# A change to a kernel

A Trainium2 kernel in Tile. Each change is traced through the code before it is run; then its result is given, and at the end why.

## The reference

~~~python
import jax, jax.numpy as jnp
from jax import lax
import numpy as np
D_MODEL = 1024
BATCH = 1
SEQ = 1024
DEPTH = 1
D_RNN = D_MODEL
RG_HEADS = 4
RG_BLOCK = D_RNN // RG_HEADS
RG_C = 8.0
CONV4_WIDTH = 4
D_CONV = D_MODEL
CONV3_WIDTH = 3
D_FF = ((8 * D_MODEL + 3 * 256 - 1) // (3 * 256)) * 256
PLE_DIM = 256
EPS = 1e-6
IN_SPLITS = (D_RNN, D_RNN, D_CONV, D_CONV, D_CONV, D_MODEL, D_MODEL)
W_IN = sum(IN_SPLITS)
IN_OFFSETS = tuple(int(v) for v in np.cumsum(IN_SPLITS)[:-1])
kernel_name = "hybrid_rglru_shortconv_block"
def rmsnorm(x, g):
    xf = x.astype(jnp.float32)
    y = xf * lax.rsqrt(jnp.mean(xf * xf, axis=-1, keepdims=True) + EPS)
    return (y * g.astype(jnp.float32)).astype(x.dtype)
def causal_depthwise_conv(x, w):
    k_w = w.shape[0]
    t = x.shape[1]
    xp = jnp.pad(x, ((0, 0), (k_w - 1, 0), (0, 0)))
    y = xp[:, 0:t] * w[0]
    for k in range(1, k_w):
        y = y + xp[:, k:k + t] * w[k]
    return y
def block_diag_linear(x, w, b):
    bsz, t, _ = x.shape
    xh = x.reshape(bsz, t, RG_HEADS, RG_BLOCK)
    y = jnp.einsum("bthi,hij->bthj", xh, w) + b
    return y.reshape(bsz, t, RG_HEADS * RG_BLOCK)
def rg_lru(x, w_r, b_r, w_i, b_i, lam):
    r = jax.nn.sigmoid(block_diag_linear(x, w_r, b_r).astype(jnp.float32))
    i = jax.nn.sigmoid(block_diag_linear(x, w_i, b_i).astype(jnp.float32))
    log_a = -RG_C * r * jax.nn.softplus(-lam.astype(jnp.float32))
    a = jnp.exp(log_a)
    mult = jnp.sqrt(-jnp.expm1(2.0 * log_a))
    u = mult * (i * x.astype(jnp.float32))
    def step(h, au):
        a_t, u_t = au
        h = a_t * h + u_t
        return h, h
    h0 = jnp.zeros((x.shape[0], x.shape[2]), jnp.float32)
    _, hs = lax.scan(step, h0, (jnp.swapaxes(a, 0, 1), jnp.swapaxes(u, 0, 1)))
    return jnp.swapaxes(hs, 0, 1).astype(x.dtype)
def hybrid_layer(x, p_i, g_mix, w_in, conv4_w, conv4_b, w_rg_r, b_rg_r, w_rg_i, b_rg_i,
                 lru_lambda, conv3_w, w_out, g_ffn, w_gate_up, w_down, g_ple, w_ple_gate, w_ple):
    h = rmsnorm(x, g_mix)
    z = h @ w_in
    rnn_x, rnn_y, conv_b, conv_c, conv_x, gate_rnn, gate_conv = jnp.split(z, IN_OFFSETS, axis=-1)
    rnn_x = causal_depthwise_conv(rnn_x, conv4_w) + conv4_b
    y_rnn = jax.nn.gelu(rnn_y) * rg_lru(rnn_x, w_rg_r, b_rg_r, w_rg_i, b_rg_i, lru_lambda)
    y_conv = conv_b * causal_depthwise_conv(conv_c * conv_x, conv3_w)
    merged = jax.nn.sigmoid(gate_rnn) * y_rnn + jax.nn.sigmoid(gate_conv) * y_conv
    x = x + merged @ w_out
    h = rmsnorm(x, g_ffn)
    g, u = jnp.split(h @ w_gate_up, 2, axis=-1)
    x = x + (jax.nn.silu(g) * u) @ w_down
    gate = jax.nn.sigmoid(rmsnorm(x, g_ple) @ w_ple_gate)
    x = x + gate * (p_i @ w_ple)
    return x
def setup_inputs(seed: int = 0) -> dict:
    key = jax.random.key(seed)
    ks = jax.random.split(key, 20)
    def nrm(k, shape, fan_in):
        return jax.random.normal(k, shape, jnp.float32) * (fan_in ** -0.5)
    def gain(k, shape):
        return 1.0 + 0.05 * jax.random.normal(k, shape, jnp.float32)
    def bias(k, shape):
        return 0.02 * jax.random.normal(k, shape, jnp.float32)
    x = jax.random.normal(ks[0], (BATCH, SEQ, D_MODEL), jnp.float32)
    p = jax.random.normal(ks[1], (DEPTH, BATCH, SEQ, PLE_DIM), jnp.float32)
    g_mix = gain(ks[2], (DEPTH, D_MODEL))
    w_in = nrm(ks[3], (DEPTH, D_MODEL, W_IN), D_MODEL)
    conv4_w = nrm(ks[4], (DEPTH, CONV4_WIDTH, D_RNN), CONV4_WIDTH)
    conv4_b = bias(ks[5], (DEPTH, D_RNN))
    w_rg_r = nrm(ks[6], (DEPTH, RG_HEADS, RG_BLOCK, RG_BLOCK), RG_BLOCK)
    b_rg_r = bias(ks[7], (DEPTH, RG_HEADS, RG_BLOCK))
    w_rg_i = nrm(ks[8], (DEPTH, RG_HEADS, RG_BLOCK, RG_BLOCK), RG_BLOCK)
    b_rg_i = bias(ks[9], (DEPTH, RG_HEADS, RG_BLOCK))
    a_c = jax.random.uniform(ks[10], (DEPTH, D_RNN), jnp.float32, minval=0.9, maxval=0.999)
    a0 = a_c ** (1.0 / RG_C)
    lru_lambda = jnp.log(a0) - jnp.log1p(-a0)
    conv3_w = nrm(ks[11], (DEPTH, CONV3_WIDTH, D_CONV), CONV3_WIDTH)
    w_out = nrm(ks[12], (DEPTH, D_MODEL, D_MODEL), D_MODEL)
    g_ffn = gain(ks[13], (DEPTH, D_MODEL))
    w_gate_up = nrm(ks[14], (DEPTH, D_MODEL, 2 * D_FF), D_MODEL)
    w_down = nrm(ks[15], (DEPTH, D_FF, D_MODEL), D_FF)
    g_ple = gain(ks[16], (DEPTH, D_MODEL))
    w_ple_gate = nrm(ks[17], (DEPTH, D_MODEL, D_MODEL), D_MODEL)
    w_ple = nrm(ks[18], (DEPTH, PLE_DIM, D_MODEL), PLE_DIM)
    g_final = gain(ks[19], (D_MODEL,))
    return {"x": x, "p": p, "g_mix": g_mix, "w_in": w_in, "conv4_w": conv4_w,
            "conv4_b": conv4_b, "w_rg_r": w_rg_r, "b_rg_r": b_rg_r, "w_rg_i": w_rg_i,
            "b_rg_i": b_rg_i, "lru_lambda": lru_lambda, "conv3_w": conv3_w, "w_out": w_out,
            "g_ffn": g_ffn, "w_gate_up": w_gate_up, "w_down": w_down, "g_ple": g_ple,
            "w_ple_gate": w_ple_gate, "w_ple": w_ple, "g_final": g_final}
def reference(x, p, g_mix, w_in, conv4_w, conv4_b, w_rg_r, b_rg_r, w_rg_i, b_rg_i,
              lru_lambda, conv3_w, w_out, g_ffn, w_gate_up, w_down, g_ple, w_ple_gate,
              w_ple, g_final):
    for i in range(DEPTH):
        x = hybrid_layer(x, p[i], g_mix[i], w_in[i], conv4_w[i], conv4_b[i], w_rg_r[i],
                         b_rg_r[i], w_rg_i[i], b_rg_i[i], lru_lambda[i], conv3_w[i], w_out[i],
                         g_ffn[i], w_gate_up[i], w_down[i], g_ple[i], w_ple_gate[i], w_ple[i])
    return rmsnorm(x, g_final)
_drawn_inputs = setup_inputs
def setup_inputs(seed=0):
    import zlib
    import numpy as np
    out = dict(_drawn_inputs(seed))
    spreads = {}
    factors = {'b_rg_r': 62.554, 'b_rg_i': 38.711, 'g_ple': 7.587}
    for name, (base, spread) in spreads.items():
        noise = np.random.default_rng([zlib.crc32(name.encode()), seed]).standard_normal(out[name].shape)
        drawn = base * np.exp(spread * noise) if base else spread * noise
        out[name] = __import__('jax').numpy.asarray(drawn.astype(out[name].dtype))
    for name, factor in factors.items():
        out[name] = (out[name] * factor).astype(out[name].dtype)
    return out
~~~

## The kernel

This version passes the check below. Parts that the changes do not touch are left out, as marked.

~~~python
from contextlib import ExitStack, nullcontext
import numpy as np
import concourse.bass as bass
import concourse.tile as tile
from concourse import mybir
from concourse.masks import make_identity
from concourse._compat import with_exitstack
F32 = mybir.dt.float32
F32R = mybir.dt.float32r
BF16 = mybir.dt.bfloat16
AF = mybir.ActivationFunctionType
ALU = mybir.AluOpType
P = 128
T = 1024
D = 1024
H = 512
DFF = 2816
NF = DFF // P
EPS = 1e-6
LEAD = 4
C_W4, C_B4, C_BR, C_BI, C_LAM, C_W3, C_GM, C_GF, C_GP, NCST = 0, 32, 40, 48, 56, 64, 88, 96, 104, 112
RX, RY, CB, CC, CX, GR, GC = range(7)
# ... lines 23 to 25 left out
def kernel_body(ctx, tc, x, pT, w_in, w_gu, w_rg, w_out, w_down, w_pg, w_ple, cst, g_fin, out):
    nc = tc.nc
    def pool(st, name, bufs):
        return st.enter_context(tc.tile_pool(name=name, bufs=bufs, reuse_waits="tile"))
    cp = ctx.enter_context(tc.tile_pool(name="cp", bufs=1))
    ops = ctx.enter_context(tc.tile_pool(name="ops", bufs=7))
    sm = ctx.enter_context(tc.tile_pool(name="sm", bufs=2))
    pp = ctx.enter_context(tc.tile_pool(name="pp", bufs=8, space=bass.MemoryType.PSUM))
    m_d = tc.dram_tile([D, T], F32, name="m_d")
    act_d = tc.dram_tile([DFF, T], F32, name="act_d")
# ... lines 36 to 38 left out
    def bank(name):
        return pp.tile([P, H], F32, tag="ps", name=name)
    def sooner(n):
        return tc.high_priority(offset=n) if n else nullcontext()
    ident = cp.tile([P, P], F32, name="ident")
    make_identity(nc, ident)
    cs = cp.tile([P, NCST], F32, name="cs")
    negc = cp.tile([P, 8], F32, name="negc")
    posc = cp.tile([P, 8], F32, name="posc")
    def col(c):
        return cs[:, c:c + 1]
    def split(hi, lo, src):
        nc.scalar.copy(hi, src)
        nc.vector.tensor_sub(lo, src, hi.bitcast(F32))
    def op_of(pieces, name):
        t = ops.tile([P, 2, 4, H], F32R, tag="op", name=name)
        k = 0
        for q in pieces:
            n = q.shape[1]
            split(t[:, 0, k:k + n], t[:, 1, k:k + n], q)
            k += n
        return t
    def each(fn, out, a, b):
        for o, i, j in zip(out, a, b):
            fn(o, i, j)
        return out
    add, sub = nc.vector.tensor_add, nc.vector.tensor_sub
    def halves(t, nk=4):
        return [t[:, 0:2], t[:, 2:nk]]
    def mm(ps, lhs, rhs, first, last, start):
        for n, (i, j) in enumerate(((1, 0), (0, 1), (0, 0))):
            nc.tensor.matmul(ps, lhs(i), rhs(j), start=start and first and n == 0,
                             stop=last and n == 2, skip_group_check=not start)
    def squares(ss, n, piece, jp):
        junk = jp.tile([P, D], BF16, tag="junk", name="junk", bufs=1)
        nc.scalar.activation(junk[:, :piece.shape[1]], piece, AF.Square, accum_out=ss[:, n:n + 1])
    def rstd(ss, nb):
        parts = ss.shape[1] // nb
        v = sm.tile([P, nb], F32, name="rv")
        if parts == 2:
            add(v, ss[:, 0:nb], ss[:, nb:2 * nb])
            ss = v
        nc.vector.tensor_scalar(out=v, in0=ss, scalar1=1.0 / D, scalar2=EPS, op0=ALU.mult, op1=ALU.add)
        s = sm.tile([P, nb], F32, name="rs")
        nc.scalar.sqrt(s, v)
        y = sm.tile([P, nb], F32, name="ry")
        nc.vector.reciprocal(y, s)
        t = sm.tile([P, nb], F32, name="rt")
        nc.vector.tensor_mul(t, y, y)
        nc.vector.tensor_mul(t, t, v)
        nc.vector.tensor_scalar(out=t, in0=t, scalar1=-0.5, scalar2=1.5, op0=ALU.mult, op1=ALU.add)
        z = sm.tile([P, nb], F32, name="rz")
        nc.vector.tensor_mul(z, y, t)
        return z
    def norm_half(xt, ss, gc, piece, spread):
        y = rstd(ss, 4)
        for b in range(4):
            if spread:
                nc.vector.tensor_scalar_mul(xt[b], xt[b], y[:, b:b + 1])
            else:
                nc.scalar.activation(xt[b], xt[b], AF.Copy, scale=y[:, b:b + 1])
        quarters = []
        for kh in range(2):
            q = [piece(), piece()]
            for k in range(4):
                kk = 4 * kh + k
                ps = bank("tp")
                for b in range(4):
                    nc.tensor.transpose(ps[:, b * P:(b + 1) * P], xt[b][:, kk * P:(kk + 1) * P], ident)
                dst = q[k // 2][:, k % 2]
                if spread and k % 2:
                    nc.vector.tensor_scalar_mul(dst, ps, col(gc + kk))
                else:
                    nc.scalar.activation(dst, ps, AF.Copy, scale=col(gc + kk))
            quarters.append(q)
        return quarters
    def right_operands(r11, r21, half1):
        o = [op_of(r11, "b11"), op_of(r21, "b21")]
        r12, r22 = half1()
        o.append(op_of(each(sub, r11, r12, r11), "t1"))
        o.append(op_of(each(sub, r11, r22, r11), "t2"))
        o.append(op_of(r22, "b22"))
# ... lines 121 to 204 stand in the diff
                ps = bank("Z")
            elif i == 5:
# ... lines 207 to 213 stand in the diff
            if i == 1:
                s1[q] = keep(ps, "s1")
            elif i == 2:
                take(q)(0, 0, ps, s1.pop(q))
            elif i == 5:
                p5[q] = keep(ps, "p5")
            elif i == 6:
                u2[q] = keep(ps, "u2")
            elif i == 3:
                take(q)(0, 1, ps, u2.pop(q))
            elif i == 7:
                take(q)(1, 1, ps, p5.pop(q))
            else:
# ... lines 227 to 232 stand in the diff
                return op_of(a[0, 0], "a11"), op_of(b[0, 0], "b11")
            if i == 2:
                return op_of(a[0, 1], "a12"), op_of(b[1, 0], "b21")
            if i == 5:
                each(add, s1, a[1, 0], a[1, 1])
                each(sub, b[0, 0], b[0, 1], b[0, 0])
                return op_of(s1, "s1"), op_of(b[0, 0], "t1")
            if i == 6:
                each(sub, a[1, 0], a[0, 0], a[1, 0])
                each(sub, a[0, 0], s1, a[0, 0])
                each(sub, b[0, 0], b[1, 1], b[0, 0])
                return op_of(a[0, 0], "s2"), op_of(b[0, 0], "t2")
            if i == 3:
                each(sub, a[0, 1], a[0, 1], a[0, 0])
                return op_of(a[0, 1], "s4"), op_of(b[1, 1], "b22")
            if i == 7:
                each(sub, b[0, 1], b[1, 1], b[0, 1])
                return op_of(a[1, 0], "s3"), op_of(b[0, 1], "t3")
            each(sub, b[1, 0], b[1, 0], b[0, 0])
            return op_of(a[1, 1], "a22"), op_of(b[1, 0], "t4")
        order = (1, 2, 5, 6, 3, 7, 4)
        gives = {1: (0, 0), 2: (0, 0), 5: (1, 1), 6: (0, 1), 3: (0, 1), 7: (1, 1), 4: (1, 0)}
        queue = [prep(1), prep(2)]
        X = [bank("X") for _ in range(4)]
        Y = None
        for n, i in enumerate(order):
            ao, bo = queue.pop(0)
            if 0 < n < 5:
                queue.append(prep(order[n + 2]))
            if i == 2:
                banks = [bank("Z") for _ in range(4)]
            elif i == 5:
                banks = Y = [bank("Y") for _ in range(4)]
            else:
                banks = Y if i == 3 else X
            for tb in range(4):
                for k in range(nk):
                    mm(banks[tb], lambda s: ao[:, s, k, tb * P:(tb + 1) * P], lambda s: bo[:, s, k, :],
                       k == 0, k == nk - 1, i in (1, 2, 5))
                with tc.high_priority(offset=100):
                    acc(gives[i][0] * 4 + tb, gives[i][1], banks[tb])
            after(i)
            if i == 1:
                mid()
                queue.append(prep(5))
    def load(pieces, src, r0, c0):
        for q in pieces:
            n = q.shape[1]
            nc.sync.dma_start(out=q, in_=src[r0:r0 + n * P, c0:c0 + H].rearrange("(k p) t -> p k t", p=P))
            r0 += n * P
    class Frame:
        def __init__(self, st, name, nq):
            self.pq = pool(st, name + "q", nq)
            self.pb = pool(st, name + "b", 4)
            self.pa = pool(st, name + "a", 4)
            self.pr = pool(st, name + "r", 4)
            self.pj = pool(st, name + "j", 1)
        def q(self, name, nk=4):
            return halves(self.pq.tile([P, 4, H], F32, tag="q", name=name), nk)
        def xs(self, name="xt"):
            return [(self.pa if b < 4 else self.pb).tile([P, D], F32, tag="x", name=name) for b in range(8)]
        def r(self):
            return self.pr.tile([P, 2, H], F32, tag="r", name="r")
        def r_late(self):
            return self.pa.tile([P, 2, H], F32, tag="x", name="r_late")
    def x_pieces():
        for half, dh in ((0, 0), (1, 1), (0, 1), (1, 0)):
            for b in range(4 * half, 4 * half + 4):
                yield b, dh
    def load_x(src, xt, part=None):
        for b, dh in x_pieces():
            nc.sync.dma_start(out=xt[b][:, dh * H:(dh + 1) * H], in_=src[b * P:(b + 1) * P, dh * H:(dh + 1) * H])
    def stats():
        return [sm.tile([P, 8], F32, name="ss") for _ in range(2)]
    def residual(xt, ss, fr, last, store):
        def acc(b, dh, ps):
            piece = xt[b][:, dh * H:(dh + 1) * H]
            add(piece, ps, piece)
        def after(i):
            if not last:
                return
            half, dh = {3: (0, 1), 7: (1, 1), 4: (1, 0)}.get(i, (None, None))
            if half is None:
                return
            if i == 3:
                for b in range(4):
                    squares(ss[0], b, xt[b][:, 0:H], fr.pj)
                    nc.sync.dma_start(out=store[b * P:(b + 1) * P, 0:H], in_=xt[b][:, 0:H])
            for b in range(4 * half, 4 * half + 4):
                piece = xt[b][:, dh * H:(dh + 1) * H]
# ... lines 323 to 332 stand in the diff
        nc.vector.memset(warm, 1.0)
        nc.scalar.sqrt(warm, warm)
        prow, wple = fr.q("prow"), fr.q("wple")
        pl, wl = (ops.tile([P, 2, 4, H], F32R, tag="op", name=n) for n in ("o_p", "o_wple"))
        for h in range(2):
            for t, o, src in ((prow, pl, pT), (wple, wl, w_ple)):
                nc.sync.dma_start(out=t[h], in_=src[:, h * H:(h + 1) * H].rearrange("(k p) t -> p k t", p=P))
                split(o[:, 0, 2 * h:2 * h + 2], o[:, 1, 2 * h:2 * h + 2], t[h])
        xt = fr.xs()
        for b in range(8):
            nc.sync.dma_start(out=xt[b], in_=x[b * P:(b + 1) * P, :])
            if b == 0:
                nc.sync.dma_start(out=cs, in_=cst)
        ss = stats()
        def ple(dh):
            for tb in range(8):
                ps = bank("ple")
                c = (tb % 4) * P
                for k in range(2):
                    mm(ps, lambda s: pl[:, s, 2 * (tb // 4) + k, c:c + P], lambda s: wl[:, s, 2 * dh + k, :],
                       k == 0, k == 1, True)
                t = fr.pj.tile([P, H], F32, tag="peo", name="peo", bufs=2)
                nc.scalar.copy(t, ps)
                nc.sync.dma_start(out=pe_d[tb * P:(tb + 1) * P, dh * H:(dh + 1) * H], in_=t)
        ple(0)
        for b in range(4):
            squares(ss[0], b, xt[b], fr.pj)
        r11, r21 = norm_half(xt[0:4], ss[0][:, 0:4], C_GM, fr.r, True)
        ple(1)
        def half1():
            for b in range(4):
                squares(ss[1], b, xt[4 + b], fr.pj)
            return norm_half(xt[4:8], ss[1][:, 0:4], C_GM, fr.r_late, True)
# ... lines 366 to 373 stand in the diff
            return zp.tile([P, H + 4], F32, tag="z", name=name)
        def ttile(name):
            return tp.tile([P, H], F32, tag="t", name=name)
        def gathered(dst, psum, sb):
            with tc.high_priority(offset=400):
                if sb is None:
                    nc.scalar.copy(dst, psum)
                else:
                    add(dst, psum, sb)
        def halo(sec, h, blk, width):
            a, b = store[sec, h, blk, 0], store[sec, h, blk, 1]
            nc.vector.memset(a[:, 4 - width:4], 0.0)
            nc.vector.tensor_copy(b[:, 4 - width:4], a[:, H + 4 - width:H + 4])
        def both(sec, h, blk):
            return (sec, h, blk, 0) in store and (sec, h, blk, 1) in store
# ... lines 389 to 403 stand in the diff
                    xr, t = store.pop((RX, h, blk, half)), xc[blk]
# ... lines 405 to 447 stand in the diff
                    r = gates[blk, 0]
                    nc.vector.scalar_tensor_tensor(out=r, in0=squared[blk], scalar=1.0, in1=r,
                                                   op0=ALU.add, op1=ALU.mult)
                yield
                for blk in range(2):
                    nc.scalar.sqrt(gates[blk, 0], gates[blk, 0])
                yield
                for blk in range(2):
                    nc.vector.tensor_mul(xc[blk], xc[blk], gates[blk, 0])
                    hs = ztile("hs")[:, 0:H]
                    nc.vector.tensor_tensor_scan(out=hs, data0=a[blk], data1=xc[blk],
                                                 initial=0.0 if half == 0 else prev[blk][:, H - 1:H],
                                                 op0=ALU.mult, op1=ALU.add)
                    prev[blk] = hs
                    store["h", h, blk, half] = hs
                yield
        lam = cs[:, C_LAM:C_LAM + 8]
        def tiny(name):
            return sm.tile([P, 8], F32, name=name, bufs=1)
        neg, e, s, q, w = tiny("neg"), tiny("e"), tiny("s"), tiny("q"), tiny("w")
        nc.vector.tensor_scalar_mul(neg, lam, -1.0)
        nc.vector.tensor_tensor(out=w, in0=neg, in1=lam, op=ALU.max)
        nc.scalar.activation(e, w, AF.Exp, scale=-1.0)
        nc.vector.tensor_scalar_add(q, e, 2.0)
        nc.vector.reciprocal(q, q)
        nc.vector.tensor_mul(s, e, q)
        nc.vector.tensor_mul(q, s, s)
        nc.vector.memset(w, 1.0 / 19)
        for n in (17, 15, 13, 11, 9, 7, 5, 3, 1):
            nc.vector.tensor_mul(w, w, q)
            nc.vector.tensor_scalar_add(w, w, 1.0 / n)
        nc.vector.tensor_mul(w, w, s)
        nc.vector.tensor_scalar_mul(w, w, 2.0)
        nc.vector.tensor_scalar_max(neg, neg, 0.0)
# ... lines 482 to 498 stand in the diff
            return store[key]
        def gate_v(h, blk, half):
            key = h, blk, half
            if ("v", *key) not in store:
                return
            v = store["v", *key]
            for sec in (CB, GC):
                if (sec, *key) in store:
                    nc.vector.tensor_mul(v, v, store.pop((sec, *key)))
        def taker(h, sec):
            def take(blk, half, psum, sb):
                key = (h, blk, half)
                if sec in (RX, CC):
                    t = store[sec, *key] = ztile("z")
                    gathered(t[:, 4:H + 4], psum, sb)
                    if sec == RX and both(RX, h, blk):
                        halo(RX, h, blk, 3)
                        if both(RX, h, 1 - blk):
                            work.append(recurrence(h))
                    return
                t = ztile("z")[:, 0:H]
                fn = {RY: AF.Gelu_apprx_tanh, GR: AF.Sigmoid, GC: AF.Sigmoid}.get(sec)
                if fn is not None and sb is None:
                    nc.scalar.activation(t, psum, fn)
                else:
                    gathered(t, psum, sb)
                    if fn is not None:
                        later(1, lambda: nc.scalar.activation(t, t, fn))
                later(2 if fn is not None else 1, lambda: use(t, *key))
            def use(t, *key):
                h, blk, half = key
                if sec == CX:
                    c = store.pop((CC, *key))
                    nc.vector.tensor_mul(c[:, 4:H + 4], c[:, 4:H + 4], t)
                    store[CX, *key] = c
                    if both(CX, h, blk):
                        halo(CX, h, blk, 2)
                        later(1, lambda: conv3(h, blk, 0))
                        later(2, lambda: conv3(h, blk, 1))
                elif sec in (CB, GC):
                    store[sec, *key] = t
                    gate_v(*key)
                elif sec == GR:
                    hs = need(("h", *key))
                    store["g", *key] = t
                    nc.vector.tensor_mul(t, t, hs)
                else:
                    v = store.pop(("v", *key))
                    nc.vector.tensor_mul(t, t, store.pop(("g", *key)))
                    add(v, v, t)
                    r0 = (2 * h + blk) * P
                    nc.sync.dma_start(out=m_d[r0:r0 + P, half * H:(half + 1) * H], in_=v)
            return take
        def conv3(h, blk, half):
            c = 2 * h + blk
            s = store.pop((CX, h, blk, half))
            v = ztile("v")[:, 0:H]
            nc.scalar.activation(v, s[:, 4:H + 4], AF.Copy, scale=col(C_W3 + 16 + c))
            def rest():
                for k in (1, 0):
                    nc.vector.scalar_tensor_tensor(out=v, in0=s[:, k + 2:k + 2 + H], scalar=col(C_W3 + 8 * k + c),
                                                   in1=v, op0=ALU.mult, op1=ALU.add)
                store["v", h, blk, half] = v
# ... lines 562 to 569 stand in the diff
    with ExitStack() as st:
        fr = Frame(st, "p2", 5)
        r1 = raw_pair("a11b11")
        a = {(0, 0): halves(r1[:, 0])}
        b = {(0, 0): halves(r1[:, 1])}
        with tc.issue_after(loaded):
            load(a[0, 0], m_d, 0, 0)
            load(b[0, 0], w_out, 0, 0)
        a[0, 1], b[1, 0] = fr.q("a12"), fr.q("b21")
        load(a[0, 1], m_d, H, 0)
        load(b[1, 0], w_out, H, 0)
        xt = fr.xs()
        bc = raw_pair("bc")
        b[0, 1], b[1, 1] = halves(bc[:, 0]), halves(bc[:, 1])
        with tc.issue_after(loaded):
            load(b[0, 1], w_out, 0, H)
        a[1, 0], a[1, 1] = fr.q("a21"), fr.q("a22")
        load(a[1, 0], m_d, 0, H)
        load(a[1, 1], m_d, H, H)
        load_x(x, xt)
        load(b[1, 1], w_out, H, H)
        ss = stats()
        acc, after = residual(xt, ss, fr, True, x2_d)
        q_r = []
        def after2(i):
            after(i)
            if i == 3:
                q_r.extend(norm_half(xt[0:4], ss[0], C_GF, fr.r, False))
        outer(a, b, fr.q("s1"), 4, acc, after2)
        hops = right_operands(*q_r, lambda: norm_half(xt[4:8], ss[1], C_GF, fr.r_late, True))
    with ExitStack() as st:
# ... lines 601 to 606 stand in the diff
                if sb is not None:
                    t = ap.tile([P, H], F32, tag="a", name="a")
                    with tc.high_priority(offset=400):
# ... lines 610 to 622 stand in the diff
        r1 = raw_pair("a11b11")
        qs = [fr.q(n) for n in ("a12", "b21", "a21", "a22", "s1")]
        bc = raw_pair("bc")
        xt = fr.xs()
        ss = stats()
        q_r = []
        for n, (f0, nk) in enumerate(chunks):
            k = [[q[0], q[1][:, 0:nk - 2]] for q in qs]
            a = {(0, 0): halves(r1[:, 0], nk), (0, 1): k[0], (1, 0): k[2], (1, 1): k[3]}
            b = {(0, 0): halves(r1[:, 1], nk), (1, 0): k[1], (0, 1): halves(bc[:, 0], nk), (1, 1): halves(bc[:, 1], nk)}
            r0, rh = f0 * P, nk * P
            with tc.issue_after(loaded):
                load(a[0, 0], act_d, r0, 0)
                load(b[0, 0], w_down, r0, 0)
            load(a[0, 1], act_d, r0 + rh, 0)
            load(b[1, 0], w_down, r0 + rh, 0)
            with tc.issue_after(loaded):
                load(b[0, 1], w_down, r0, H)
            load(a[1, 0], act_d, r0, H)
            load(a[1, 1], act_d, r0 + rh, H)
            if n == 0:
                load_x(x2_d, xt)
            load(b[1, 1], w_down, r0 + rh, H)
            acc, after = residual(xt, ss, fr, n == 2, x3_d)
            def after4(i):
                after(i)
                if n == 2 and i == 3:
                    q_r.extend(norm_half(xt[0:4], ss[0], C_GP, fr.r, False))
            outer(a, b, k[4], nk, acc, after4)
        raws = {(j, dh): fr.q("b") for dh in range(2) for j in range(2)}
        right = {}
        for dh in range(2):
            for j in range(2):
                load(raws[j, dh], w_pg, j * H, dh * H)
        def op_b(dh):
            for j in range(2):
                right[j, dh] = op_of(raws[j, dh], "b")
        def op_in_x(pieces, name):
            t = [[fr.pa.tile([P, 2, H], F32R, tag="x", name=name) for _ in range(2)] for _ in range(2)]
            for n, q in enumerate(pieces):
                split(t[0][n], t[1][n], q)
            return lambda s, k: t[s][k // 2][:, k % 2]
        def op_a(quarters):
            o = [op_of(quarters[0], "a")]
            return [lambda s, k: o[0][:, s, k], op_in_x(quarters[1], "a")]
        gf = fr.pj.tile([P, D], F32, tag="gf", name="gf")
        nc.sync.dma_start(out=gf, in_=g_fin)
        fin, fss = {}, {}
        def gate(b, dh, left):
            ps = bank("pg")
            c = (b % 4) * P
            for n, (i, j) in enumerate(((1, 0), (0, 1), (0, 0))):
                for k in range(8):
                    nc.tensor.matmul(ps, left[k // 4](i, k % 4)[:, c:c + P], right[k // 4, dh][:, j, k % 4, :],
                                     start=n + k == 0, stop=n == 2 and k == 7)
            if b not in fin:
                t = fin[b] = fr.pq.tile([P, 2, D], F32, tag="q", name="fin")
                nc.sync.dma_start(out=t[:, 0], in_=x3_d[b * P:(b + 1) * P, :])
                nc.sync.dma_start(out=t[:, 1], in_=pe_d[b * P:(b + 1) * P, :])
                fss[b] = sm.tile([P, 2], F32, name="fss", bufs=4)
            cols = slice(dh * H, (dh + 1) * H)
            xr, pr = fin[b][:, 0, cols], fin[b][:, 1, cols]
            nc.scalar.activation(ps, ps, AF.Sigmoid)
            nc.vector.tensor_mul(pr, ps, pr)
            add(xr, xr, pr)
            squares(fss[b], dh, xr, fr.pj)
            if dh == 0:
                return
            y = rstd(fss[b], 1)
            xr = fin[b][:, 0]
            nc.vector.scalar_tensor_tensor(out=xr, in0=xr, scalar=y, in1=gf, op0=ALU.mult, op1=ALU.mult)
            nc.sync.dma_start(out=out[b * P:(b + 1) * P, :], in_=xr)
        left0 = op_a(q_r)
        op_b(0)
        for b in range(2):
            gate(b, 0, left0)
        op_b(1)
        late = [p for n in ("r12", "r22") for p in fr.q(n)]
        q_late = norm_half(xt[4:8], ss[1], C_GP, lambda: late.pop(0), True)
        for b in range(2, 4):
            gate(b, 0, left0)
        left1 = [op_of(q_late[0], "a"), op_of(q_late[1], "a")]
        left1 = [lambda s, k, o=o: o[:, s, k] for o in left1]
        for b in range(4):
            gate(b, 1, left0)
        for b in range(4, 8):
            for dh in range(2):
                gate(b, dh, left1)
# ... lines 711 to 716 left out
def _arrays(x, p, g_mix, w_in, conv4_w, conv4_b, w_rg_r, b_rg_r, w_rg_i, b_rg_i, lru_lambda, conv3_w, w_out,
# ... lines 718 to 720 left out
    gu = n(w_gate_up)[0].reshape(D, 2, NF, P).transpose(0, 2, 1, 3)
    rg = np.stack([n(w_rg_r)[0], n(w_rg_i)[0]])
    return {
# ... lines 724 to 726 left out
        "w_gu": _pair_rows(gu),
        "w_rg": c(rg.reshape(2, 4, 2, P, 256).transpose(1, 3, 0, 2, 4)),
# ... lines 729 to 750 left out
~~~

## The check

Each version is built for the chip and then run in the instruction-level simulator with its race detector on. The run must end, and the outputs must be finite and agree with the reference within bounds. A version can fail by a data race, a semaphore race, a deadlock, NaN or inf, wrong values, a read of memory that it has not written, or a refusal by the build. The simulator fills memory that was never written with NaN and refuses most reads of bytes that still belong to an earlier tile. Tile gives a tile its slot at its first write; tiles of one tag take their slots in the order in which the code first writes them, while other ready work may be reordered; a deadlock over slots is found when the kernel is built. The race detector takes semaphore waits and drains, with what follows from them, as order. Queue order serves between TensorE's matmuls and transposes, except in the row-tile case below; on another engine it does not order a compute instruction's write after an earlier compute instruction's read, whatever the distance. It also counts as data races, when nothing orders them, two engines on one PSUM bank and 32-partition quadrant, reads included; two matmuls from different row tiles of one tiling mode into one bank and quadrant; and two Pool instructions in which different Q7 cores both read or both write the same 16 partitions, the cores being counted from each operand's start partition. A wait on an engine's compute instruction covers its earlier compute instructions. Most reads of SBUF or PSUM bytes last written under another tensor's name are refused, padding included.

## Change 1, to the kernel above

~~~diff
--- before.py
+++ after.py
@@ -121,84 +121,65 @@
         o.append(op_of(each(sub, r12, r22, r12), "t3"))
         o.append(op_of(each(sub, r21, r21, r11), "t4"))
         return o
-    def stream(st, srcs, hops, take, pump=lambda: None, ahead=4, early=0):
-        wp, wr, ev, ws, wq = st
-        made = [0]
-        made_of = [0, 0, 0]
+    def stream_pools(st):
+        return {n: pool(st, n, bufs) for n, bufs in (("w1", 5), ("w2", 4), ("wp", 5), ("ev", 4), ("ws", 2), ("wq", 2))}
+    def stream(pools, srcs, hops, take, pump=lambda: None, ahead=3, early=0):
         n_pairs = len(srcs)
-        seq = []
-        for q in range(min(LEAD, n_pairs)):
-            seq += [(q, 1), (q, 2)]
+        order = (1, 2, 6, 5, 7, 3, 4)
+        lead = min(LEAD, n_pairs)
+        seq = [(q, i) for q in range(lead) for i in (1, 2)]
+        slots = []
         for q in range(n_pairs):
-            nxt = [(q + 1, i) for i in (1, 2)] if LEAD <= q + 1 < n_pairs else []
-            main = [(q, 5), (q, 6), (q, 3), (q, 7)]
-            if q and seq[-1] == (q - 1, 4) and q < LEAD:
-                seq[-1:] = [main[0], (q - 1, 4)]
-                main = main[1:]
-            seq += main + nxt[:1] + [(q, 4)] + nxt[1:]
-        raws, dma = {}, [None]
-        def raw(q, blk):
-            if (q, blk) not in raws:
-                t = wr.tile([P, 8, P], F32, tag="wr", name="raw")
-                dma[0] = nc.sync.dma_start(out=t, in_=srcs[q][blk])
-                raws[q, blk] = t[:, 0:4], t[:, 4:8]
-            return raws[q, blk]
-        def tmp(fn, a, b, name):
-            t = ws.tile([P, 4, P], F32, tag="ws", name=name)
-            fn(t, a, b)
-            return t
-        sums = {}
+            base = 5 * q if q < lead else 5 * (lead - 1) + 7 * (q - lead + 1)
+            slots += [(base + 2 * n, q, i) for n, i in enumerate(order) if n > 1 or q >= lead]
+        seq += [(q, i) for _, q, i in sorted(slots)]
+        parts, dma = {}, [None]
+        def part(q, i, j):
+            if (q, i, j) not in parts:
+                t = pools["w%d" % i].tile([P, 4, P], F32, tag="w", name="part")
+                dma[0] = nc.sync.dma_start(out=t, in_=srcs[q][i - 1][:, 4 * (j - 1):4 * j])
+                parts[q, i, j] = t
+            return parts[q, i, j]
         def source(q, i):
-            if i == 1:
-                s = raw(q, 0)[0]
-            elif i == 2:
-                s = raw(q, 0)[1]
-                if q < LEAD:
-                    del raws[q, 0]
-            elif i == 5:
-                (a11, a12), (a21, a22) = raw(q, 0), raw(q, 1)
-                s = tmp(add, a21, a22, "s1")
-                sums[q, 6] = tmp(sub, s, a11, "s2")
-            elif i == 6:
-                s = sums[q, 6]
-                (a11, a12), (a21, a22) = raw(q, 0), raw(q, 1)
-                sums[q, 3] = tmp(sub, a12, s, "s4")
-            elif i == 3:
-                s = sums[q, 3]
-            elif i == 7:
-                s = tmp(sub, raw(q, 0)[0], raw(q, 1)[0], "s3")
-            else:
-                s = raw(q, 1)[1]
-            return (s,)
+            if i < 3:
+                s = part(q, 1, i)
+                if q < lead:
+                    del parts[q, 1, i]
+                return (s,)
+            if i == 6:
+                a11, a12, a21, a22 = (part(q, *ij) for ij in ((1, 1), (1, 2), (2, 1), (2, 2)))
+                s1 = parts[q, 0, 0] = pools["ws"].tile([P, 4, P], F32, tag="ws", name="s1")
+                add(s1, a21, a22)
+                sub(a21, a11, a21)
+                sub(a11, s1, a11)
+                sub(a12, a12, a11)
+            return (parts.pop((q, *{6: (1, 1), 5: (0, 0), 7: (2, 1), 3: (1, 2), 4: (2, 2)}[i])),)
         def high(s):
-            made[0] += 1
-            t = (wq if made[0] % 7 == 0 else wp).tile([P, 2, 4, P], F32R, tag="wop", name="wop")
+            t = pools["wq" if len(ready[2]) % 7 > 4 else "wp"].tile([P, 2, 4, P], F32R, tag="wop", name="wop")
             nc.scalar.copy(t[:, 0], s)
             return t, s
         def low(t, s):
             sub(t[:, 1], s, t[:, 0].bitcast(F32))
             return t
-        steps = [(source, ahead + 2), (high, ahead + 1), (low, ahead)]
         ready = [list(seq), [], [], []]
         def advance(n):
-            for j, (fn, lead) in enumerate(steps):
-                k = made_of[j]
-                while k < min(n + lead, len(seq)):
-                    with sooner(150 if k < 2 * LEAD else 0):
+            for j, (fn, by) in reversed(list(enumerate(((source, 2), (high, 1), (low, 0))))):
+                k = n + ahead + by
+                if 0 <= k < len(seq):
+                    with sooner(150 if k < 2 * lead else 0):
                         ready[j + 1].append(fn(*ready[j][k]))
-                    k += 1
-                made_of[j] = k
         def keep(ps, name):
-            t = ev.tile([P, H], F32, tag="ev", name=name)
+            t = pools["ev"].tile([P, H], F32, tag="ev", name=name)
             with tc.high_priority(offset=400):
                 nc.scalar.copy(t, ps)
             return t
-        order = (1, 2, 5, 6, 3, 7, 4)
-        advance(0)
+        right = dict(zip((1, 2, 5, 6, 3, 7, 4), hops))
+        for n in range(-ahead - 2, 0):
+            advance(n)
         X, Y, s1, p5, u2 = {}, {}, {}, {}, {}
         for n, (q, i) in enumerate(seq):
+            advance(n)
             w = ready[3][n]
-            advance(n + 1)
             if i == 1:
                 ps = X[q] = bank("X")
             elif i == 2:
@@ -207,7 +188,7 @@
                 ps = Y[q] = bank("Y")
             else:
                 ps = (Y if i == 3 else X)[q]
-            r = hops[order.index(i)]
+            r = right[i]
             with sooner(150 if n < early else 0):
                 for k in range(4):
                     mm(ps, lambda s: w[:, s, k, :], lambda s: r[:, s, k, :], k == 0, k == 3, i in (1, 2, 5))
@@ -227,6 +208,25 @@
                 take(q)(1, 0, ps, None)
             pump()
         return dma[0].ins
+    def deferred(work=()):
+        due, count = [], [0]
+        def later(n, fn):
+            if n:
+                due.append((count[0] + n, fn))
+            else:
+                fn()
+        def pump():
+            count[0] += 1
+            now = [fn for n, fn in due if n <= count[0]]
+            due[:] = [(n, fn) for n, fn in due if n > count[0]]
+            for fn in now:
+                fn()
+            if work and next(work[0], False) is False:
+                work.pop(0)
+        def flush():
+            while due or work:
+                pump()
+        return later, pump, flush
     def outer(a, b, s1, nk, acc, after=lambda i: None, mid=lambda: None):
         def prep(i):
             if i == 1:
@@ -323,10 +323,6 @@
                 squares(ss[half], 4 * dh + b % 4, piece, fr.pj)
                 nc.sync.dma_start(out=store[b * P:(b + 1) * P, dh * H:(dh + 1) * H], in_=piece)
         return acc, after
-    def stream_pools(st):
-        wr = pool(st, "wr", 4)
-        wp, ev, ws = pool(st, "wp", 6), pool(st, "ev", 3), pool(st, "ws", 3)
-        return wp, wr, ev, ws, pool(st, "wq", 1)
     with ExitStack() as st:
         fr = Frame(st, "p0", 5)
         warm = sm.tile([P, 1], F32, name="warm", bufs=1)
@@ -366,8 +362,8 @@
         hops = right_operands(r11, r21, half1)
     with ExitStack() as st:
         sp = stream_pools(st)
-        wp, wr = sp[:2]
-        zp = pool(st, "zp", 12)
+        wp = sp["wp"]
+        zp = pool(st, "zp", 11)
         tp = pool(st, "tp", 6)
         store = {}
         def ztile(name):
@@ -389,15 +385,34 @@
         def recurrence(h):
             prev = [None, None]
             for half in range(2):
-                xc, xo, gates, a = [], [], {}, []
+                xc, xo, rw, raw, gates, a = [], [], [], [], {}, []
                 for blk in range(2):
                     c = 2 * h + blk
                     t = ttile("xc")
                     nc.scalar.activation(t, store[RX, h, blk, half][:, 4:H + 4], AF.Identity,
                                          scale=col(C_W4 + 24 + c), bias=col(C_B4 + c))
                     xc.append(t)
-                raw = wr.tile([P, 2, 2, 256], F32, tag="wr", name="rg_raw")
-                nc.sync.dma_start(out=raw, in_=w_rg[h])
+                for g in range(2):
+                    t = sp["w2"].tile([P, 2, 256], F32, tag="w", name="rg_raw")
+                    nc.sync.dma_start(out=t, in_=w_rg[h][:, g])
+                    raw.append(t)
+                def gate_high(g):
+                    t = wp.tile([P, 2, 2, 256], F32R, tag="wop", name="rg_w")
+                    nc.scalar.copy(t[:, 0], raw[g])
+                    rw.append(t)
+                def gate_low(g):
+                    sub(rw[g][:, 1], raw[g], rw[g][:, 0].bitcast(F32))
+                def gate_mm(g):
+                    for blk in range(2):
+                        ps = gates[blk, g] = bank("rg")
+                        for it in range(2):
+                            mm(ps, lambda s: rw[g][:, s, it, blk * P:(blk + 1) * P], lambda s: xo[it][:, s],
+                               it == 0, it == 1, True)
+                def gate_out(g):
+                    for blk in range(2):
+                        t = ttile("gate")
+                        nc.scalar.activation(t, gates[blk, g], AF.Sigmoid, bias=col((C_BR, C_BI)[g] + 2 * h + blk))
+                        gates[blk, g] = t
                 yield
                 for blk in range(2):
                     c = 2 * h + blk
@@ -405,43 +420,36 @@
                     for k in (2, 1, 0):
                         nc.vector.scalar_tensor_tensor(out=t, in0=xr[:, k + 1:k + 1 + H], scalar=col(C_W4 + 8 * k + c),
                                                        in1=t, op0=ALU.mult, op1=ALU.add)
-                    yield
+                gate_high(0)
+                yield
                 for blk in range(2):
                     t = wp.tile([P, 2, H], F32R, tag="wop", name="xo")
                     nc.scalar.copy(t[:, 0], xc[blk])
                     xo.append(t)
-                yield
-                rw = wp.tile([P, 2, 2, 256], F32R, tag="wop", name="rg_w")
-                nc.scalar.copy(rw[:, 0], raw[:, 0])
+                gate_low(0)
+                yield
                 for blk in range(2):
                     sub(xo[blk][:, 1], xc[blk], xo[blk][:, 0].bitcast(F32))
-                yield
-                sub(rw[:, 1], raw[:, 0], rw[:, 0].bitcast(F32))
-                yield
-                for g, bias in ((0, C_BR), (1, C_BI)):
-                    for blk in range(2):
-                        ps = bank("rg")
-                        for it in range(2):
-                            mm(ps, lambda s: rw[:, s, it, blk * P:(blk + 1) * P], lambda s: xo[it][:, s],
-                               it == 0, it == 1, True)
-                        t = gates[blk, g] = ttile("gate")
-                        nc.scalar.activation(t, ps, AF.Sigmoid, bias=col(bias + 2 * h + blk))
-                    if g == 0:
-                        rw = wp.tile([P, 2, 2, 256], F32R, tag="wop", name="rg_w")
-                        nc.scalar.copy(rw[:, 0], raw[:, 1])
-                        yield
-                        sub(rw[:, 1], raw[:, 1], rw[:, 0].bitcast(F32))
-                    yield
-                for blk in range(2):
-                    nc.vector.tensor_mul(xc[blk], xc[blk], gates[blk, 1])
+                gate_high(1)
+                yield
+                gate_mm(0)
+                gate_low(1)
+                yield
+                gate_out(0)
+                gate_mm(1)
+                yield
+                gate_out(1)
+                for blk in range(2):
                     c = 2 * h + blk
                     r = gates[blk, 0]
                     t = ttile("a")
                     nc.scalar.activation(t, r, AF.Exp, scale=negc[:, c:c + 1])
                     nc.scalar.activation(r, r, AF.Tanh, scale=posc[:, c:c + 1])
                     a.append(t)
+                yield
                 squared = [bank("m2"), bank("m2")]
                 for blk in range(2):
+                    nc.vector.tensor_mul(xc[blk], xc[blk], gates[blk, 1])
                     nc.scalar.activation(squared[blk], a[blk], AF.Square)
                 yield
                 for blk in range(2):
@@ -482,17 +490,8 @@
         nc.vector.tensor_add(w, w, neg)
         nc.vector.tensor_scalar_mul(posc, w, 8.0)
         nc.vector.tensor_scalar_mul(negc, w, -8.0)
-        work, due, count = [], [], [0]
-        def later(n, fn):
-            due.append((count[0] + n, fn))
-        def pump():
-            count[0] += 1
-            now = [fn for n, fn in due if n <= count[0]]
-            due[:] = [(n, fn) for n, fn in due if n > count[0]]
-            for fn in now:
-                fn()
-            if work and next(work[0], False) is False:
-                work.pop(0)
+        work = []
+        later, pump, flush = deferred(work)
         def need(key):
             while key not in store:
                 next(work[0])
@@ -562,8 +561,7 @@
                 gate_v(h, blk, half)
             later(1, rest)
         loaded = stream(sp, [w_in[s * 4 + h] for h, s in PAIRS], hops, lambda n: taker(*PAIRS[n]), pump=pump, early=1)
-        while due or work:
-            pump()
+        flush()
     def raw_pair(name):
         t = ops.tile([P, 2, 4, H], F32, tag="op", name=name)
         return t
@@ -601,6 +599,7 @@
         sp = stream_pools(st)
         ap = pool(st, "ap", 10)
         held = {}
+        later, pump, flush = deferred()
         def swiglu(f):
             def take(blk, half, psum, sb):
                 t = psum
@@ -610,13 +609,16 @@
                         add(t, psum, sb)
                 if blk == 0:
                     nc.scalar.activation(t, t, AF.Silu)
-                    held[f, half] = t
-                else:
-                    r = held.pop((f, half))
-                    nc.vector.tensor_mul(r, t, r)
-                    nc.sync.dma_start(out=act_d[f * P:(f + 1) * P, half * H:(half + 1) * H], in_=r)
+                held[f, blk, half] = t
+                if (f, 1 - blk, half) in held:
+                    later(1 if sb is not None else 0, lambda: product(half))
+            def product(half):
+                r, u = held.pop((f, 0, half)), held.pop((f, 1, half))
+                nc.vector.tensor_mul(r, u, r)
+                nc.sync.dma_start(out=act_d[f * P:(f + 1) * P, half * H:(half + 1) * H], in_=r)
             return take
-        loaded = stream(sp, [w_gu[f] for f in range(NF)], hops, swiglu, early=3)
+        loaded = stream(sp, [w_gu[f] for f in range(NF)], hops, swiglu, pump, early=3)
+        flush()
     with ExitStack() as st:
         fr = Frame(st, "p4", 5)
         chunks = ((0, 3), (6, 4), (14, 4))
~~~

### Trace

1. Hunks in order.
 - `stream_pools` moves up: w1 5, w2 4, wp 5, ev 4, ws 2, wq 2.
 - `stream`: product order 1,2,6,5,7,3,4; half-size weight tiles; in-place sums; `advance` reversed and called before `w = ready[3][n]`.
 - `right[i]` replaces `hops[order.index(i)]`.
 - `deferred` added.
 - Old `stream_pools` removed; zp goes from 12 to 11.
 - `recurrence`: gate weights as two w2 tiles, stages regrouped.
 - `later`/`pump`/`flush` taken from `deferred`.
 - `swiglu`: product deferred.

2. Space. Stream pools before: wr 4x4096, wp 6x4096, ev 3x2048, ws 3x2048, wq 4096 = 57344. After: 9x2048 + 5x4096 + 4x2048 + 2x2048 + 2x4096 = 59392, so +2048. One zp tile less is -(516x4) = -2064, padded to 32 bytes -2080. Net -32 bytes in the mixer stage. In the FFN stage `ap` (10x2048) replaces zp and tp, so the peak stays lower there. It fits.

3. Algebra. X holds P1; 6 makes P1+P6 (kept as u2), 7 adds P7, 4 adds the last. Y starts at 5 (kept as p5), then 3 adds. `take(1,1,X,p5)` follows 5 and 7; `take(0,1,Y,u2)` follows 6 and 3. u2 is copied before 7 alters X, in traced order.
 `zip((1,2,5,6,3,7,4), hops)` gives 5→t1, 6→t2, 3→b22, 7→t3, 4→t4, which is the order in which `right_operands` appends. Start flags remain on 1, 2, 5, each opening its own whole bank, so no `first_mm` clears another group's bits.

4. In-place sums. `add(s1,a21,a22)`; `sub(a21,a11,a21)` = s3 with the original a11; `sub(a11,s1,a11)` = s2; `sub(a12,a12,a11)` = s4 with the new a11. The pops map 6→(1,1), 5→(0,0), 7→(2,1), 3→(1,2), 4→(2,2). Correct.
 Question: for q ≥ 4, is a12 overwritten by source 6 before low(q,2) reads it? q=4 has 2 at slot 24, q3's 3 at 25, and 6 at 26, so k6 = k2+2. Source 6 is traced at n = k6-5 = k2-3, the same n as low(k2). `reversed(...)` traces low first. For q=5: 31, q4's 3 at 32, 33; same gap. Closed by `reversed`. For q < 4 the parts are deleted and loaded anew.

5. Pipeline indices. n=-5: source k=0. n=-4: high k=0, source k=1. n=-3: low 0, high 1, source 2. n=0: low 3, high 4, source 5, so `ready[3][0]` exists. At the tail, k is bounded by len(seq). Each stage reads what the previous call appended.

6. Sequence and banks. After eight lead entries: q0 6,5,7; q1 6; q0 3; q1 5; q0 4; q1 7; q2 6; and so on. X0..X3 plus Y0 or Y1 are live; Y0 ends at slot 10, Y1 starts at 11. At slot 22, (22,2,4) sorts before (22,4,1), so X2 is consumed before X4. The gate banks add two at a time: `gate_out(0)` is traced before `gate_mm(1)`. Eight suffice.

7. wop slots. `len(ready[2]) % 7 > 4` puts two of seven in wq, five in wp. A wp tile reuses that of k-7; high(k) is traced at n=k-4, after matmul k-7. With gate tiles: rg_w0, s, xo0, xo1, s', rg_w1 is six for five slots. Can rg_w1 be starved? `gate_mm(0)` needs only rg_w0, xo0, xo1 and banks; earlier stream matmuls own wops allocated before rg_w0. It frees rg_w0, so rg_w1 proceeds. Delay, not a cycle.

8. w2 slots. A pair takes a21, a22 at source 6; a22(q) survives past source(q+1,6). With rg0, rg1 queued before that source: rg_w0 precedes high(q+1,6) in wp order, so rg0 is freed by `gate_low(0)`; a21(q) is freed by low(q,7). The remainder a22(q), rg1, a21(q+1), a22(q+1) is exactly four. In the reverse order rg0 gets the fourth slot and rg1 follows low(q,4), which precedes rg_w1. It closes with no slack.

9. w1, ws, ev. w1: a12(q) lasts until low(q,3), a11(q+1) and a12(q+1) join: about three to four of five. ws: s1 lasts from 6 to 5, two suffice. ev: u2(q), p5(q), s1(q+1) or u2(q+1), at most four.

10. tp slots. xc 2 + gates 4 = 6, then `ttile("a")` is traced before `tensor_mul(xc[blk], xc[blk], gates[blk, 1])`. Does `a` wait for a multiply that waits for `a`? The multiply is on VectorE and reads only xc and gates[blk,1]; it needs no new tile, and other ready work may be reordered ahead. It frees gates[blk,1]; then Exp gets its slot. Not a cycle.

11. Gate data. `w_rg[h][:, g]` is [P,2,256], filling the tile; `rw[g][:, s, it, ...]` indexes [P,2,2,256] as before. rw, raw, xo are per half and the lambdas run at once. Sigmoid biases are the same columns. `gates[blk, g]` is a bank until `gate_out` replaces it. The two `m2` banks are written by Square and consumed in the next step.

12. Taker ordering. Product 7 now delivers (1,1) before (0,1). `both` is met for block 0 at 3 and for block 1 at 4, so the halo copy reads written halves and recurrence is appended at 4. Per key, sections still arrive in pair order, with at least five slots between pairs against delays of one or two pumps. PAIRS is left out, so whether a RY use could come before its v cannot be read.

13. zp at 11. Taking as an example RX, CC, CX, CB for the lead: recurrence starts at index 14 and hs appears near 24. Live there, before releases are taken off: RX half 1 (2), CC/CX 4, CB00, v00, v01, hs 2, one CX temporary: 12. The temporary is released by `tensor_mul(c..., t)`, and a CX tile by `rest`, neither needing a new z tile. It fits on that order, with little slack; the actual order is unprinted.

14. `swiglu`. 2 stores (0,0); 7 stores (1,1); 3 finds (1,1) and defers one pump; 4 has sb None, finds (0,0), and `later(0, ...)` runs product at once. `tensor_mul(r,u,r)` has one PSUM input, which the Trainium skill's PSUM page allows on VectorE. `half` is local to each take. `flush()` drains the last one before the pools close. ap peak is about seven of ten.

15. `loaded` is still the last weight DMA; the first loads of the next frame attach to it as before. The part DMAs write whole tiles under their own names, so no byte is read unwritten.

16. Weighing. No certain fault was found; algebra, indices and space close. The risk is a slot cycle, in w2 (exact fit) or zp (unseen PAIRS). The riskiest new access is the overwrite of a12 by source 6, closed by `reversed(list(enumerate(...)))`. Forecast: it passes; otherwise a deadlock over slots at build.

Verdict before the run: it passes the check (chance of passing: 73 in 100).

### Result

The version passed the check.

## Why change 1 passed

A near version gave wrong values:

~~~text
output 0 (1, 1024, 1024): relative error 6.429e-01 (under 2e-2 is asked for); farthest at (0, 404, 320): 0.8622158765792847 for -4.434624195098877
~~~

From that version to this one:

~~~diff
--- before.py
+++ after.py
@@ -155,7 +155,6 @@
                 sub(a12, a12, a11)
             return (parts.pop((q, *{6: (1, 1), 5: (0, 0), 7: (2, 1), 3: (1, 2), 4: (2, 2)}[i])),)
-        made = [0, 0, 0]
         def high(s):
-            t = pools["wq" if made[1] % 7 > 4 else "wp"].tile([P, 2, 4, P], F32R, tag="wop", name="wop")
+            t = pools["wq" if len(ready[2]) % 7 > 4 else "wp"].tile([P, 2, 4, P], F32R, tag="wop", name="wop")
             nc.scalar.copy(t[:, 0], s)
             return t, s
@@ -163,12 +162,11 @@
             sub(t[:, 1], s, t[:, 0].bitcast(F32))
             return t
-        steps = [(source, ahead + 2), (high, ahead + 1), (low, ahead)]
         ready = [list(seq), [], [], []]
         def advance(n):
-            for j, (fn, lead_by) in enumerate(steps):
-                while made[j] < min(n + lead_by, len(seq)):
-                    with sooner(150 if made[j] < 2 * lead else 0):
-                        ready[j + 1].append(fn(*ready[j][made[j]]))
-                    made[j] += 1
+            for j, (fn, by) in reversed(list(enumerate(((source, 2), (high, 1), (low, 0))))):
+                k = n + ahead + by
+                if 0 <= k < len(seq):
+                    with sooner(150 if k < 2 * lead else 0):
+                        ready[j + 1].append(fn(*ready[j][k]))
         def keep(ps, name):
             t = pools["ev"].tile([P, H], F32, tag="ev", name=name)
@@ -177,9 +175,10 @@
             return t
         right = dict(zip((1, 2, 5, 6, 3, 7, 4), hops))
-        advance(0)
+        for n in range(-ahead - 2, 0):
+            advance(n)
         X, Y, s1, p5, u2 = {}, {}, {}, {}, {}
         for n, (q, i) in enumerate(seq):
+            advance(n)
             w = ready[3][n]
-            advance(n + 1)
             if i == 1:
                 ps = X[q] = bank("X")
~~~

The riskiest spot is the in-place reuse of the weight parts. For pairs with `q >= lead`, `parts` is kept, so `sub(a12, a12, a11)` in product 6's source overwrites the tile that product 2 takes as `s`. For q = 4, product 2 has slot 24, (3, 3) has 25, product 6 has 26, so product 6 is two entries later. With `ahead` 3, source(k), high(k-1) and low(k-2) fall in one `advance` call, so low of product 2 meets source of product 6 there. `reversed(list(enumerate(...)))` emits low first.

The near version runs `steps` as source, high, low at the same distances. Its `low` then computes s4 minus the high part of a12, so high plus low is about s4 = a12 - s2 where product 2 needs a12. Every pair from q = 4 on, in both streams, gets a wrong product 2. Dependencies follow the order in which the code writes the instructions, so nothing is unordered: the result is finite and wrong, which fits the error of 6.429e-01. The message names no instruction, but the other differing lines keep the same counts and distances. The rule comes from the code.

The kernel before the change also ran source first, but `tmp` wrote sums to separate `ws` tiles.

On a chip. No chip run of this version is shown, and a pass in the simulator leaves that open.

The trace in hindsight. The forecast was right. Step 4 decided it: it posed the overwrite of a12 before low, got slots 24 to 26 and the shared `advance` call, and closed it with `reversed`; the near run confirms that this order matters.

Step 12 is false in "at least five slots between pairs": the lead emits (q,1),(q,2) back to back, so block (0,0) of successive lead pairs arrives two pumps apart.

Steps 12 and 13 rest on left-out PAIRS; the live z tiles in step 13 assumed a section order. The pass settles the open doubts about w2's four slots and the eleven zp slots for this build. Step 14 is false, without harm, in "`flush()` drains the last one": `later(1, ...)` in `take` of product 3 is run by the `pump()` that ends the same loop pass, and product 4 runs its `product` at once, so nothing is left in `due` for that `flush()`. No second fault was claimed.

To carry over. When a software pipeline begins to overwrite its source tiles in place, check for each overwritten tile whether its last reader is emitted before the overwrite within the same pipeline call, including the order of the stages inside that call.
